# A change to a kernel

A Trainium2 kernel in Tile. Each change is traced through the code before it is run; then its result is given, and at the end why.

## The inputs

From the reference program:

~~~python
D_MODEL = 1024
BATCH = 1
SEQ = 2048
DEPTH = 1
GRID_W = 64
CTX_LEN = 256
N_HEADS = 8
N_KV_HEADS = 2
HEAD_DIM = 64
KV_GROUP = N_HEADS // N_KV_HEADS
ATTN_WIDTH = N_HEADS * HEAD_DIM
KV_WIDTH = N_KV_HEADS * HEAD_DIM
WINDOW = 128
BLOCK = 128
ROPE_THETA = 10000.0
POOL_WINDOWS = (2, 4, 8, 16)
N_POOL_GROUPS = 4
POOL_WIDTH = D_MODEL - ATTN_WIDTH
POOL_GROUP_DIM = POOL_WIDTH // N_POOL_GROUPS
MIX_WIDTH = ATTN_WIDTH + POOL_WIDTH
IN_COLS = ATTN_WIDTH + 2 * KV_WIDTH + POOL_WIDTH
N_EXPERTS = 64
TOP_K = 8
N_EXPERT_GROUPS = 8
EXPERTS_PER_GROUP = N_EXPERTS // N_EXPERT_GROUPS
TOPK_GROUPS = 4
D_EXPERT = 256
D_SHARED = 256
ROUTED_SCALE = 2.5
EXPERT_BLOCK = 128
EPS = 1e-6
kernel_name = "hybrid_window_gqa_pool_moe_dit_layer"
F32 = jnp.float32
_drawn_inputs = setup_inputs
def setup_inputs(seed: int = 0) -> dict:
    key = jax.random.key(seed)
    ks = jax.random.split(key, 24)
    D, L = D_MODEL, DEPTH
    def nrm(k, shape, scale):
        return jax.random.normal(k, shape, F32) * scale
    return {
        "x": nrm(ks[0], (BATCH, SEQ, D), 1.0),
        "c": nrm(ks[1], (BATCH, D), 1.0),
        "ctx": nrm(ks[2], (BATCH, CTX_LEN, D), 1.0),
        "c_ctx": nrm(ks[3], (D,), 1.0),
        "w_ada": nrm(ks[4], (L, D, 6 * D), 0.5 * D ** -0.5),
        "b_ada": nrm(ks[5], (L, 6 * D), 0.02),
        "norm1_g": 1.0 + nrm(ks[6], (L, D), 0.05),
        "norm2_g": 1.0 + nrm(ks[7], (L, D), 0.05),
        "w_in": nrm(ks[8], (L, D, IN_COLS), D ** -0.5),
        "attn_sink": nrm(ks[9], (L, N_HEADS), 0.5),
        "pool_w": nrm(ks[10], (L, N_POOL_GROUPS, POOL_GROUP_DIM, POOL_GROUP_DIM), POOL_GROUP_DIM ** -0.5),
        "pool_scale": 1.0 + nrm(ks[11], (L, POOL_WIDTH), 0.1),
        "w_out": nrm(ks[12], (L, MIX_WIDTH, D), MIX_WIDTH ** -0.5),
        "w_router": nrm(ks[13], (L, D, N_EXPERTS), D ** -0.5),
        "router_bias": nrm(ks[14], (L, N_EXPERTS), 0.01),
        "w_gate": nrm(ks[15], (L, N_EXPERTS, D, D_EXPERT), D ** -0.5),
        "w_up": nrm(ks[16], (L, N_EXPERTS, D, D_EXPERT), D ** -0.5),
        "w_down": nrm(ks[17], (L, N_EXPERTS, D_EXPERT, D), D_EXPERT ** -0.5),
        "ws_gate": nrm(ks[18], (L, D, D_SHARED), D ** -0.5),
        "ws_up": nrm(ks[19], (L, D, D_SHARED), D ** -0.5),
        "ws_down": nrm(ks[20], (L, D_SHARED, D), D_SHARED ** -0.5),
        "final_g": 1.0 + nrm(ks[21], (D,), 0.05),
    }
def setup_inputs(seed=0):
    import zlib
    import numpy as np
    out = dict(_drawn_inputs(seed))
    spreads = {}
    factors = {'attn_sink': 8.0}
    for name, (base, spread) in spreads.items():
        noise = np.random.default_rng([zlib.crc32(name.encode()), seed]).standard_normal(out[name].shape)
        drawn = base * np.exp(spread * noise) if base else spread * noise
        out[name] = __import__('jax').numpy.asarray(drawn.astype(out[name].dtype))
    for name, factor in factors.items():
        out[name] = (out[name] * factor).astype(out[name].dtype)
    return out
~~~

## The kernel

This version passes the check below. Parts that the changes do not touch are left out, as marked.

~~~python
import functools
from contextlib import ExitStack
import numpy as np
import concourse.bass as bass
import concourse.tile as tile
from concourse import mybir
from concourse._compat import with_exitstack
F32 = mybir.dt.float32
F32R = mybir.dt.float32r
BF = mybir.dt.bfloat16
I32 = mybir.dt.int32
AF = mybir.ActivationFunctionType
# ... lines 13 to 16 left out
P = 128
D = 1024
# ... lines 19 to 36 left out
RAWS = 6
# ... lines 38 to 58 left out
    before = np.broadcast_to((g[None, :] < g[:, None]).astype(f).reshape(1, 64), (P, 64))
# ... lines 60 to 78 left out
def layer(ctx: ExitStack, tc, a, rope, cpack, out, stop=99):
    nc = tc.nc
    V, G, A, T, SY = nc.vector, nc.gpsimd, nc.scalar, nc.tensor, nc.sync
    x = a["x"][0]
    dp = ctx.enter_context(tc.tile_pool(name="dscr", bufs=1, space=DRAM))
# ... lines 84 to 93 left out
    const = ctx.enter_context(tc.tile_pool(name="const", bufs=1))
# ... lines 95 to 111 left out
    def init_tables(pool):
        zero = pool.tile([P, D], F32, name="raw")
# ... lines 114 to 120 left out
    def split(hi, lo, src, E=V):
        return (A.activation(hi, src, AF.Copy),
                E.tensor_tensor(lo, src, hi.bitcast(F32), op=OP.subtract))
    def mm3(ps, lh, ll, rh, rl, first=True, last=True):
        T.matmul(ps, lh, rh, start=first, stop=False)
        T.matmul(ps, lh, rl, start=False, stop=False)
        T.matmul(ps, ll, rh, start=False, stop=last)
    def rstd_of(pool, ssq, tag=""):
# ... lines 129 to 138 left out
        for _ in range(3):
# ... lines 140 to 150 left out
    def wait_for(later, earlier):
        tc.add_manual_dep(later.ins, earlier.ins.name, mybir.DependencyInfo(
            mybir.DependencyClass.Sync, mybir.DependencyReason.DATA), reason="room on the queues")
    def by_chunk(ap):
        return ap.rearrange("p (q c) -> p c q", c=8)
    def norm_mod(pool, small, xt, am, bm, name, E=G, store=None, bufs=1, chunked=False):
# ... lines 157 to 159 left out
        if store is not None:
# ... lines 161 to 169 left out
    with ExitStack() as ph:
        wp = ph.enter_context(tc.tile_pool(name="p_w", bufs=1))
        hp = ph.enter_context(tc.tile_pool(name="p_h", bufs=1))
        qp = ph.enter_context(tc.tile_pool(name="p_pool", bufs=1))
        sp = ph.enter_context(tc.tile_pool(name="p_s", bufs=1))
        small = ph.enter_context(tc.tile_pool(name="p_small", bufs=2))
        pq = ph.enter_context(tc.tile_pool(name="p_q", bufs=2, space=PSUM))
        pt = ph.enter_context(tc.tile_pool(name="p_t", bufs=3, space=PSUM))
        pm = ph.enter_context(tc.tile_pool(name="p_m", bufs=1, space=PSUM))
# ... lines 179 to 182 left out
        A.activation(cs, craw, AF.Exp, scale=-1.0)
# ... lines 184 to 191 left out
        def load_x(src):
            xt = hp.tile([P, D], F32, name="xt", bufs=2)
            SY.dma_start(xt, src)
            return xt
        def token_tile(xt, am_, bm_, E=G):
            h = norm_mod(hp, small, xt, am_, bm_, "h", E)
            hh, hl = [], []
            for u in range(2):
# ... lines 200 to 202 left out
                hi = hp.tile([P, 4, P], F32R, name="hh", bufs=4)
                lo = sp.tile([P, 4, P], F32R, name="hl", bufs=4)
                split(hi, lo, ps)
                hh += [hi[:, k] for k in range(4)]
                hl += [lo[:, k] for k in range(4)]
            return hh, hl
        def store_kv(ps_k, ps_v, t0, rp):
# ... lines 210 to 214 left out
            for r in range(2):
                if rp is None:
# ... lines 217 to 225 left out
        with tc.tile_pool(name="p_early", bufs=1, side="right") as ep:
# ... lines 227 to 237 left out
            for m, n in enumerate((2, 3, 0, 1)):
# ... lines 239 to 241 left out
                for j0 in range(0, 8, 2):
                    wa = ep.tile([P, 2, 512], F32, name="wa", bufs=6)
                    SY.dma_start(wa, wada[:, j0:j0 + 2, sl])
                    hi, lo = wih[:, j0:j0 + 2, c0:c0 + 512], wil[:, j0:j0 + 2, c0:c0 + 512]
                    split(hi, lo, wa, G if j0 == 2 else V)
                    for j in range(2):
                        jj = j0 + j
                        T.matmul(ps[:4, :512], cs4[:, :, jj], hi[:, j], start=(jj == 0), stop=False)
                        T.matmul(ps[:4, :512], cs4[:, :, jj], lo[:, j], start=False, stop=(jj == 7))
# ... lines 251 to 256 left out
                half = slice((n % 2) * 512, (n % 2) * 512 + 512)
                for r in range(2):
                    pb = pt.tile([P, 512], F32, name="tr")
                    T.matmul(pb, both[:, r:r + 1].to_broadcast([4, P]), mr, start=True, stop=True)
                    if n >= 2:
                        V.scalar_tensor_tensor((am, amc)[r][:, half], pb, 1.0, ng[:, half], op0=OP.add, op1=OP.mult)
                    else:
                        A.activation((bm, bmc)[r][:, half], pb, AF.Copy)
# ... lines 265 to 280 left out
        with tc.tile_pool(name="p_late", bufs=1, reuse_waits="tile", side="right") as lp:
# ... lines 282 to 322 left out
            def wout_prep(k):
                raw = lp.tile([P, D], F32, name="raw")
                SY.dma_start(raw, a["w_out"][0, k * P:(k + 1) * P, :])
                if k < 4:
                    G.tensor_tensor(raw, raw, g1, op=OP.mult)
                else:
                    for n in range(2):
                        ps = pm.tile([P, 512], F32, name="pp")
                        T.matmul(ps, pwT[:, k - 4, :], raw[:, n * 512:(n + 1) * 512], start=True, stop=True)
                        V.tensor_tensor(raw[:, n * 512:(n + 1) * 512], ps, g1[:, n * 512:(n + 1) * 512],
                                        op=OP.mult)
                hi = lp.tile([P, D], F32R, name="whi")
                lo = lp.tile([P, D], F32R, name="wlo")
                split(hi, lo, raw)
                SY.dma_start(WOd[:, 0, k], hi.bitcast(F32))
                SY.dma_start(WOd[:, 1, k], lo.bitcast(F32))
            def fold_prep():
                pw = lp.tile([P, 4, P], F32, name="raw")
# ... lines 341 to 353 left out
            def pool_sums(ch):
                E = V if ch == 8 else G
                lo, hi, src, o = chunk(ch)
                ln = src.shape[2]
                pw[ch] = qp.tile([P, 4, 280], F32, name="pw", bufs=1)
                for g in range(4):
                    cur = src[:, g, :]
# ... lines 361 to 372 left out
                    assert a0 <= o and a1 >= o + hi - lo
            def pool_diff(ch):
                lo, hi, src, o = chunk(ch)
                n = hi - lo
                sm = pw.pop(ch)
                for h in range(2):
# ... lines 379 to 381 left out
                    for g in range(2):
                        V.scalar_tensor_tensor(d[:, g, :n], sm[:, 2 * h + g, o:o + n], 1.0 / WINDOWS[2 * h + g],
                                               src[:, 2 * h + g, o:o + n], op0=OP.mult, op1=OP.subtract)
                    for edge, c0, p0 in ((0, 0, 0), (8, 8, n - 8)):
                        if ch == edge:
                            ic = cst[:, C_EDGE:C_EDGE + 64].rearrange("p (g c) -> p g c", g=4)[:, gs, c0:c0 + 8]
                            V.tensor_tensor(d[:, :, p0:p0 + 8], sm[:, gs, o + p0:o + p0 + 8], ic, op=OP.mult)
                            V.tensor_tensor(d[:, :, p0:p0 + 8], d[:, :, p0:p0 + 8],
                                            src[:, gs, o + p0:o + p0 + 8], op=OP.subtract)
                    split(do[:, 0, :, :n], do[:, 1, :, :n], d[:, :, :n])
                    SY.dma_start(Dd[:, :, gs, lo:hi], do[:, :, :, :n].bitcast(F32))
# ... lines 393 to 463 left out
    def route(i, h2, idt, hT, wr, rb, small, pst, psm, tag):
# ... lines 465 to 474 left out
        A.activation(sc, pl[:, :NE], AF.Exp, scale=-1.0)
# ... lines 476 to 508 left out
    def dispatch(i, sel, gt, cum, small, psm, tag):
# ... lines 510 to 529 left out
        si = small.tile([P, 8], I32, name="si")
        V.tensor_scalar(si, s8, -1.0, None, op0=OP.add)
# ... lines 532 to 536 left out
        for k in range(8):
            st = G.indirect_dma_start(out=TAB, in_=pay[:, k, :], in_offset=None,
                                      out_offset=bass.IndirectOffsetOnAxis(ap=si[:, k:k + 1], axis=0))
# ... lines 540 to 542 left out
    with ExitStack() as ph:
        ep = ph.enter_context(tc.tile_pool(name="a_e", bufs=1, reuse_waits="tile", side="right"))
        vp_ = ph.enter_context(tc.tile_pool(name="a_vw", bufs=1, reuse_waits="tile", side="right"))
        es_ = ph.enter_context(tc.tile_pool(name="a_es", bufs=1, reuse_waits="tile", side="right"))
        ev = ph.enter_context(tc.tile_pool(name="a_ev", bufs=1, reuse_waits="tile", side="right"))
        np_ = ph.enter_context(tc.tile_pool(name="a_nm", bufs=2, reuse_waits="tile"))
        tp_ = ph.enter_context(tc.tile_pool(name="a_th", bufs=1, reuse_waits="tile"))
        wps = [ph.enter_context(tc.tile_pool(name="a_w%d" % n, bufs=1, reuse_waits="tile")) for n in range(2)]
        vp = ph.enter_context(tc.tile_pool(name="a_v", bufs=1, reuse_waits="tile"))
        lp = ph.enter_context(tc.tile_pool(name="a_l", bufs=1, reuse_waits="tile"))
        small = ph.enter_context(tc.tile_pool(name="a_small", bufs=2, reuse_waits="tile"))
        pss = ph.enter_context(tc.tile_pool(name="a_ss", bufs=2, space=PSUM, reuse_waits="tile"))
        pst = ph.enter_context(tc.tile_pool(name="a_t", bufs=2, space=PSUM, reuse_waits="tile"))
        psm = ph.enter_context(tc.tile_pool(name="a_m", bufs=2, space=PSUM, reuse_waits="tile"))
# ... lines 557 to 590 left out
        live = {}
# ... lines 592 to 596 left out
        def scores(i, kv):
# ... lines 598 to 604 left out
            for j in range(4):
# ... lines 606 to 612 left out
                V.tensor_tensor_reduce(pj[:, :nk], ss[:, CTX:CTX + nk], mk, scale=-HD ** -0.5,
                                       scalar=nsink[:, h:h + 1], op0=OP.add, op1=OP.min,
                                       accum_out=nm[:, j:j + 1])
                A.activation(pj[:, :nk], pj[:, :nk], AF.Exp, bias=nm[:, j:j + 1], scale=-1.0,
                             accum_out=den[:, j:j + 1])
                pr.append(pj)
# ... lines 619 to 623 left out
            for j in range(4):
                A.activation(pr[j][:, :nk], pr[j][:, :nk], AF.Copy, scale=den[:, j:j + 1])
            live[i][kv] = pr
        def values(i, kv):
            vw, nl = live[i]["v"], live[i]["qk"][2]
            if kv == 0:
                live[i]["at"] = (vp.tile([P, 4, P], F32R, name="ath", bufs=2),
                                 vp.tile([P, 4, P], F32R, name="atl", bufs=2))
# ... lines 632 to 645 left out
            lo = tp_.tile([64, 4, P], F32, name="pvl", bufs=2)
            A.activation(lo, pv[64:128], AF.Copy)
            af = tp_.tile([P, 2, P], F32, name="af", bufs=2)
            for r in range(2):
                V.tensor_tensor(af[64 * r:64 * r + 64], pv[0:64, r::2, :], lo[:, r::2, :], op=OP.add)
# ... lines 651 to 657 left out
                lh, ll = (dw[:, 0, k], dw[:, 1, k]) if k < 4 else (ath[:, k - 4], atl[:, k - 4])
                kk = (k + 4) % 8
                mm3(po, lh, ll, wo[n][0][:, kk], wo[n][1][:, kk], k == 0, k == 7)
            tail["add"] = V.tensor_tensor(xt[:, sl], po, xt[:, sl], op=OP.add)
            if n == 1:
                late = i >= NT - 2
                h2 = norm_mod(lp, small, xt, am, bm, *(("xt", V) if i == NT - 1 else ("h2", V if late else G)),
                              (A if late else SY, ACC[i * P:(i + 1) * P, :]), 2 if i == NT - 1 else 1, True)
                (G if late else SY).dma_start(X2[i * P:(i + 1) * P, :], h2)
                live[i]["h2"] = h2
        def routed(i):
            hT = tp_.tile([P, 8, P], F32, name="hT")
            h2 = live.pop(i)["h2"]
            return route(i, h2, ident, hT, wr, rb, small, pst, psm, "mm")
        scores(0, 0)
        for u in (1, 0):
            for n in range(2):
                for m in range(2):
                    wo_in = G.dma_start(wo[n][m][:, 4 * u:4 * u + 4],
                                        WOd[:, m, 4 * u:4 * u + 4, n * 512:n * 512 + 512])
                    wait_for(wo_in, tail["q"])
        SY.dma_start(wr, a["w_router"][0].rearrange("(p k) e -> p k e", p=P))
        SY.dma_start(rb, bcast(a["router_bias"]))
        scores(0, 1)
        for i in range(NT + 1):
            if i + 2 < NT:
                with tc.issue_after(wo_in.ins) if i == 0 else ExitStack():
                    load_qk(i + 2)
            if i + 1 < NT:
                load_v(i + 1)
            if i < NT:
                load_dx(i)
            if i < NT:
                for u in range(2):
                    values(i, u)
                    if i:
                        project(i - 1, u)
                    if i + 1 < NT:
                        scores(i + 1, u)
                    if i >= 2:
                        if u == 0:
                            sg_ = routed(i - 2)
                        else:
                            cum = dispatch(i - 2, *sg_, cum, small, psm, "mm")
            else:
                project(NT - 1, 0)
                project(NT - 1, 1)
        cumc = const.tile([P, NE], BF, name="cumc")
        V.tensor_copy(cumc, cum)
    if stop <= 2:
        return scr
    wgu = (a["w_gate"][0], a["w_up"][0])
    with ExitStack() as ph:
        rawp = ExitStack()
        rp_ = rawp.enter_context(tc.tile_pool(name="m_raw", bufs=1, reuse_waits="tile", side="right"))
        wp = ph.enter_context(tc.tile_pool(name="m_w", bufs=1, reuse_waits="tile"))
        xp = ph.enter_context(tc.tile_pool(name="m_x", bufs=1, reuse_waits="tile"))
        wp2 = ph.enter_context(tc.tile_pool(name="m_w2", bufs=1, reuse_waits="tile"))
        yp = ph.enter_context(tc.tile_pool(name="m_y", bufs=1, reuse_waits="tile"))
        gp = ph.enter_context(tc.tile_pool(name="m_g", bufs=1, reuse_waits="tile"))
        small = ph.enter_context(tc.tile_pool(name="m_small", bufs=3, reuse_waits="tile"))
        psg = ph.enter_context(tc.tile_pool(name="m_pg", bufs=3, space=PSUM, reuse_waits="tile"))
# ... lines 720 to 765 stand in the diff
        def fetch(rows, load):
            xs = []
            for b in range(0, rows, P):
                r = min(P, rows - b)
                xg = gp.tile([P, D], F32R, name="xg", bufs=5)
                xs.append((xg, b, r, load(xg.bitcast(F32), b, r)))
            return xs
        lastx = []
        def transpose_x(xs):
            rows = sum(r for _, _, r, _ in xs)
            parts = []
            for name in ("xh", "xl"):
                if rows <= 256:
                    t = xp.tile([P, 8, 256], F32R, name=name, bufs=3)
                    parts.append([t[:, :4], t[:, 4:]])
                else:
                    parts.append([xp.tile([P, 4, 512], F32R, name=name, bufs=3) for _ in range(2)])
            xh, xl = parts
            def step(xg, b, r, done, u):
                tp = xg.bitcast(F32).rearrange("p (k t) -> p k t", k=8)[:, 4 * u:4 * u + 4, :]
                if not done:
                    tr = pst.tile([P, 4, P], F32R, name="tr")
                    for k in range(4):
                        T.transpose(tr[:, k, :r], xg[:r, (4 * u + k) * P:(4 * u + k + 1) * P], identr[:r, :r])
                    tp = tr.bitcast(F32)[:, :, :r]
                lastx[:] = [split(xh[u][:, :, b:b + r], xl[u][:, :, b:b + r], tp)[1]]
            return (xh, xl), [functools.partial(step, *x, u) for x in xs for u in range(2)]
        def ffn1(rows, xh, xl, gu, steps=()):
            steps = list(steps)
            each = -(-len(steps) // 4)
            def some():
                for _ in range(min(each, len(steps))):
                    steps.pop(0)()
            hh = [yp.tile([P, 512], F32R, name="fhh", bufs=4) for _ in range(2)]
            hl = [yp.tile([P, 512], F32R, name="fhl", bufs=4) for _ in range(2)]
            if rows >= 256:
                sgs = []
                for u in range(2):
                    for f in range(2):
                        ps_ = psg.tile([P, 512], F32, name="g")
                        fs = slice(f * P, (f + 1) * P)
                        for k in range(8):
                            w = gu[u][k // 4]
                            mm3(ps_[:, :rows], w[:, 0, k % 4, fs], w[:, 1, k % 4, fs],
                                xh[k // 4][:, k % 4, :rows], xl[k // 4][:, k % 4, :rows], k == 0, k == 7)
                        some()
                        if u == 0:
                            sg = yp.tile([P, 512], F32, name="sg", bufs=2)
                            A.activation(sg[:, :rows], ps_[:, :rows], AF.Silu)
                            sgs.append(sg)
                        else:
                            V.tensor_tensor(sgs[f][:, :rows], ps_[:, :rows], sgs[f][:, :rows], op=OP.mult)
                            split(hh[f][:, :rows], hl[f][:, :rows], sgs[f][:, :rows])
            else:
                for b in range(0, rows, P):
                    r = min(P, rows - b)
                    pg = psg.tile([P, 2, DE], F32, name="g")
                    for u in range(2):
                        for k in range(8):
                            w = gu[u][k // 4]
                            mm3(pg[:r, u], xh[k // 4][:, k % 4, b:b + r], xl[k // 4][:, k % 4, b:b + r],
                                w[:, 0, k % 4], w[:, 1, k % 4], k == 0, k == 7)
                    sg = yp.tile([P, 512], F32, name="sg", bufs=2)
                    sv = sg[:r, :DE]
                    A.activation(sv, pg[:r, 0], AF.Silu)
                    V.tensor_tensor(sv, pg[:r, 1], sv, op=OP.mult)
                    tp = pst.tile([P, 4, P], F32, name="tr")
                    for f in range(2):
                        T.transpose(tp[:, f, :r], sg[:r, f * P:(f + 1) * P], ident[:r, :r])
                    for f in range(2):
                        split(hh[f][:, b:b + r], hl[f][:, b:b + r], tp[:, f, :r])
            while steps:
                some()
            return hh, hl
        def ffn2(rows, hh, hl, wd, put):
            for b in range(0, rows, P):
                r = min(P, rows - b)
                y = [None]
                for n in range(2):
                    py = psy.tile([P, 512], F32, name="y")
                    for f in range(2):
                        mm3(py[:r], hh[f][:, b:b + r], hl[f][:, b:b + r], wd[f][0][:, n * 512:(n + 1) * 512],
                            wd[f][1][:, n * 512:(n + 1) * 512], f == 0, f == 1)
                    put(b, r, n, py, y)
        def units(rows):
            if rows <= 512:
                return [(0, rows)]
            w = 256 if rows <= 640 else 384
            return [(0, w), (w, rows - w)]
        TV = TAB.rearrange("(e p b) t -> e p (b t)", e=NE, p=P)
        def gather(xg, idx):
            G.indirect_dma_start(out=xg, out_offset=None, in_=X2,
                                 in_offset=bass.IndirectOffsetOnAxis(ap=idx, axis=0))
        def scatter(y, idx):
            G.indirect_dma_start(out=ACC, out_offset=bass.IndirectOffsetOnAxis(ap=idx, axis=0),
                                 in_=y, in_offset=None, compute_op=OP.add)
# ... lines 862 to 868 stand in the diff
                return True
            return load
        def run(work, between, at):
            flat = []
            for si, (raw, us) in enumerate(work):
# ... lines 874 to 883 stand in the diff
            xt[0], steps = transpose_x(xs.pop(0))
            for step in steps:
                step()
            between(0)
            between(1)
            for n, (si, ui, nu, rows, load, put) in enumerate(flat):
                at(n, len(flat))
                flush = at(n + 1, len(flat), True)
                if flush:
                    behind()
                steps = []
                if n and n + 1 < len(flat):
                    xt[n + 1], steps = transpose_x(xs.pop(n + 1))
# ... lines 897 to 905 stand in the diff
                if n + 2 < len(flat):
# ... lines 907 to 917 stand in the diff
                    behind = lambda: None
            behind()
        def shared_put(o):
            def put(b, r, n, py, y):
                if n == 0:
                    y[0] = yp.tile([P, D], F32, name="yo", bufs=2)
                A.activation(y[0][:, n * 512:(n + 1) * 512], py, AF.Copy)
                if n == 1:
                    scatter(y[0], tok[:, (o + b) // P:(o + b) // P + 1])
            return put
        eo_k = const.tile([1, NE], I32, name="eok")
        nov = const.tile([1, 1], I32, name="nov")
        ovt = const.tile([1, 2, 192], I32, name="ovt")
        THR = dp.tile([P, 192], F32, name="THR")
        def sort_experts(sp, cum):
            ec = sp.tile([NE, 68 + 192], F32, name="ec")
            SY.dma_start(ec, cpack[:NE, C_ECOL:C_ECOL + 260])
            item = ec[:, 68:]
            pc = psy.tile([P, 512], F32, name="y")
            T.matmul(pc[:NE, :NE], onesb[:, :NE], cum, start=True, stop=True)
            pc2 = psy.tile([P, 512], F32, name="y")
            T.matmul(pc2[:NE, 0:1], cum, onesb[:, 0:1], start=True, stop=True)
            cv = sp.tile([NE, 2], F32, name="cv")
            V.tensor_copy(cv[:, 0:1], pc2[:NE, 0:1])
            V.tensor_copy(cv[:, 1:2], ec[:, 64:65])
            eq = sp.tile([NE, NE], F32, name="meq")
            V.scalar_tensor_tensor(eq, pc[:NE, :NE], cv[:, 0:1], ec[:, :NE], op0=OP.is_equal, op1=OP.mult)
            rank = sp.tile([NE, 1], F32, name="rank")
            oh = sp.tile([NE, NE], F32, name="oh")
            V.scalar_tensor_tensor(oh, pc[:NE, :NE], cv[:, 0:1], eq, op0=OP.is_gt, op1=OP.add, accum_out=rank)
            V.tensor_scalar(oh, item[:, :NE], rank, None, op0=OP.is_equal)
            po = psy.tile([P, 512], F32, name="y")
            T.matmul(po[:1, :NE], ec[:, 64:65], oh, start=True, stop=True)
            eo = sp.tile([1, NE], I32, name="eo")
            V.tensor_copy(eo, po[:1, :NE])
            ps = psy.tile([P, 512], F32, name="y")
            T.matmul(ps[:NE, 0:2], oh, cv, start=True, stop=True)
            cj = sp.tile([NE, 2], F32, name="cj")
            V.tensor_copy(cj, ps[:NE, 0:2])
            nb = sp.tile([NE, 1], I32, name="nb")
            V.tensor_scalar(nb, cj[:, 0:1], 127.0, None, op0=OP.add)
            V.tensor_scalar(nb, nb, 7, None, op0=OP.logical_shift_right)
            nv = sp.tile([NE, 1], F32, name="nv")
            V.tensor_tensor(nv, nb, ec[:, 66:67], op=OP.subtract)
            ov = sp.tile([NE, 1], F32, name="ov")
            V.scalar_tensor_tensor(ov, cj[:, 0:1], ec[:, 65:66], nv, op0=OP.is_gt, op1=OP.mult)
            ovb = sp.tile([NE, 1], BF, name="ovb")
            V.tensor_copy(ovb, ov)
            pv = psy.tile([P, 512], F32, name="y")
            T.matmul(pv[:NE, 0:1], tri[:NE, :NE], ovb, start=True, stop=True)
            T.matmul(pv[:NE, 1:2], onesb[:NE, :NE], ovb, start=True, stop=True)
            st = sp.tile([NE, 2], F32, name="st")
            V.tensor_copy(st, pv[:NE, 0:2])
            V.tensor_copy(nov, st[0:1, 1:2])
            en = sp.tile([NE, 1], F32, name="en")
            V.tensor_tensor(en, st[:, 0:1], ov, op=OP.add)
            aw = sp.tile([NE, 192], F32, name="aw")
            V.tensor_scalar(aw, item, st[:, 0:1], None, op0=OP.is_ge)
            V.scalar_tensor_tensor(aw, item, en, aw, op0=OP.is_lt, op1=OP.mult)
            vals = sp.tile([NE, 2], F32, name="vals")
            V.tensor_tensor(vals[:, 0:1], ec[:, 66:67], st[:, 0:1], op=OP.subtract)
            V.scalar_tensor_tensor(vals[:, 1:2], vals[:, 0:1], -float(P), ec[:, 65:66], op0=OP.mult, op1=OP.add)
# ... lines 980 to 984 left out
            V.tensor_tensor(ovt[:, 1, :], pb[:1, 0:192], item[0:1], op=OP.add)
            thw = sp.tile([NE, P], F32, name="thw")
            V.tensor_copy(thw, vals[:, 1:2].to_broadcast([NE, P]))
            pth = psy.tile([P, 512], F32, name="y")
            T.matmul(pth[:, 0:192], thw, aw, start=True, stop=True)
            itb = sp.tile([P, 192], F32, name="itb")
            SY.dma_start(itb, cpack[:, C_ITEM:C_ITEM + 192])
            V.scalar_tensor_tensor(itb, itb, -float(P), pth[:, 0:192], op0=OP.mult, op1=OP.add)
            SY.dma_start(THR, itb)
            V.tensor_copy(eo_k, eo)
        rt = ExitStack()
        late = {}
        def between(part):
            if part == 0:
                rp = rt.enter_context(tc.tile_pool(name="m_route", bufs=1, reuse_waits="tile"))
                wr = yp.tile([P, 8, NE], F32, name="fhh", bufs=4)
                SY.dma_start(wr, a["w_router"][0].rearrange("(p k) e -> p k e", p=P))
                rb = rp.tile([P, NE], F32, name="rb")
                SY.dma_start(rb, bcast(a["router_bias"]))
                late["r"] = rp, wr, rb
                late["cum"] = cumc
            if part == 2:
                with tc.tile_pool(name="m_sort", bufs=1, reuse_waits="tile") as sp:
                    sort_experts(sp, late["cum"])
                return
            rp, wr, rb = late["r"]
            i = NT - 2 + part
            h2 = gp.tile([P, D], F32R, name="xg", bufs=5)
            SY.dma_start(h2.bitcast(F32), X2[i * P:(i + 1) * P, :])
            hT = yp.tile([P, D], F32, name="yo", bufs=2).rearrange("p (k t) -> p k t", k=8)
            sel = route(i, h2, identr, hT, wr, rb, rp, pst, psy, "y")
            late["cum"] = dispatch(i, *sel, late["cum"], rp, psy, "y")
            if part == 1:
                cumf = const.tile([P, NE], BF, name="cumc2")
                V.tensor_copy(cumf, late["cum"])
                late["cum"] = cumf
                rt.close()
        def expert_of(j):
            with tc.issue_after(last[0].ins) if last else ExitStack():
                return SY.value_load(eo_k[0:1, j:j + 1], min_val=0, max_val=NE - 1)
        tabs = {}
        def table(n):
            if n < len(order):
                nb = -(-CAPS[order[n]] // P)
                tabs[n] = small.tile([P, 5, 2], F32, name="tb", bufs=8)
                last[:] = [SY.dma_start(tabs[n][:, :nb], TV[bass.ds(expert_of(order[n]), 1)]
                                        .rearrange("o p b -> p (o b)")[:, :2 * nb])]
        def slot(n, j):
            def raw():
                if n == 0:
                    for m in range(3):
                        table(m)
                e = expert_of(j)
                r = raw_weights(wgu[0][bass.ds(e, 1)].rearrange("o (p c) f -> p (o c) f", p=P),
                                wgu[1][bass.ds(e, 1)].rearrange("o (p c) f -> p (o c) f", p=P),
                                a["w_down"][0][bass.ds(e, 1)].rearrange("o (c p) f -> p (o c) f", p=P))
                table(n + 3)
                return r
            us = []
            for o, w in units(CAPS[j]):
                def load(xg, b, r, o=o, n_=n):
                    gather(xg[:r], tabs[n_][:r, (o + b) // P, 0:1].bitcast(I32))
                def put(b, r, n, py, y, o=o, n_=n):
# ... lines 1048 to 1054 stand in the diff
                        scatter(y[0][:r], tabs[n_][:r, q, 0:1].bitcast(I32))
                us.append((w, load, put))
            return raw, us
        order = []
        for j in range(NE // 2):
            order += [j, NE - 1 - j]
        def overflow(sp):
            n_ov = nc.values_load(nov[0:1, 0:1], min_val=0, max_val=192)
            with tc.For_i(0, n_ov, 1) as it:
                e = SY.value_load(ovt[0:1, 0, bass.ds(it, 1)], min_val=0, max_val=NE - 1)
                q = SY.value_load(ovt[0:1, 1, bass.ds(it, 1)], min_val=0, max_val=15)
                tb = sp.tile([P, 2], F32, name="otb")
                SY.dma_start(tb, TV[bass.ds(e, 1)].rearrange("o p (b t) -> p (o b) t", t=2)[:, bass.ds(q, 1), :]
                             .rearrange("p b t -> p (b t)"))
                th = sp.tile([P, 1], F32, name="oth")
                SY.dma_start(th, THR[:, bass.ds(it, 1)])
                pid = sp.tile([P, 2], F32, name="opid")
                G.iota(pid[:, 0:1], pattern=[[0, 1]], base=0, channel_multiplier=1,
                       allow_small_or_imprecise_dtypes=True)
                V.tensor_scalar(pid[:, 1:2], pid[:, 0:1], th, None, op0=OP.is_ge)
                rows = sp.tile([P, 2], F32, name="orow")
                V.tensor_copy(rows[:, 0:1], tb[:, 0:1].bitcast(I32))
                V.tensor_scalar(rows[:, 0:1], rows[:, 0:1], float(S), None, op0=OP.subtract)
                V.tensor_tensor(rows[:, 0:1], rows[:, 0:1], pid[:, 0:1], op=OP.subtract)
                V.tensor_scalar(pid[:, 0:1], pid[:, 0:1], float(S), None, op0=OP.add)
                V.scalar_tensor_tensor(rows[:, 0:1], rows[:, 0:1], pid[:, 1:2], pid[:, 0:1],
                                       op0=OP.mult, op1=OP.add)
                idx = sp.tile([P, 1], I32, name="oidx")
                V.tensor_copy(idx, rows[:, 0:1])
                V.tensor_tensor(rows[:, 1:2], tb[:, 1:2], pid[:, 1:2], op=OP.mult)
                xg = sp.tile([P, D], F32, name="oxg")
                gather(xg, idx[:, 0:1])
                xT = sp.tile([P, 8, P], F32, name="oxT")
                for u in range(2):
                    tp = pst.tile([P, 4, P], F32, name="tr")
                    for k in range(4):
                        T.transpose(tp[:, k, :], xg[:, (4 * u + k) * P:(4 * u + k + 1) * P], ident)
                    A.activation(xT[:, 4 * u:4 * u + 4, :], tp, AF.Copy)
                pg = psg.tile([P, 512], F32, name="g")
                for u in range(2):
                    wg = sp.tile([P, 8, DE], F32, name="owg")
                    SY.dma_start(wg, wgu[u][bass.ds(e, 1)].rearrange("o (p c) f -> p (o c) f", p=P))
                    for k in range(8):
                        T.matmul(pg[:, u * DE:(u + 1) * DE], xT[:, k, :], wg[:, k, :], start=(k == 0),
                                 stop=(k == 7))
                wd = sp.tile([P, 2, D], F32, name="owg")
                SY.dma_start(wd, a["w_down"][0][bass.ds(e, 1)].rearrange("o (c p) f -> p (o c) f", p=P))
                sg = sp.tile([P, DE], F32, name="osg")
                A.activation(sg, pg[:, :DE], AF.Silu)
                V.tensor_tensor(sg, pg[:, DE:], sg, op=OP.mult)
                tp = pst.tile([P, 4, P], F32, name="tr")
                for f in range(2):
                    T.transpose(tp[:, f, :], sg[:, f * P:(f + 1) * P], ident)
                hT_ = sp.tile([P, 2, P], F32, name="ohT")
                V.tensor_copy(hT_, tp[:, :2])
                yo = sp.tile([P, D], F32, name="oyo")
                for n in range(2):
                    py = psy.tile([P, 512], F32, name="y")
                    for f in range(2):
                        T.matmul(py, hT_[:, f, :], wd[:, f, n * 512:(n + 1) * 512],
                                 start=(f == 0), stop=(f == 1))
                    V.scalar_tensor_tensor(yo[:, n * 512:(n + 1) * 512], py, rows[:, 1:2],
                                           g2[:, n * 512:(n + 1) * 512], op0=OP.mult, op1=OP.mult)
                scatter(yo, idx[:, 0:1])
        fin = {}
        def final_load(t, ac=None):
            if ac is None:
                ac = fin["p"].tile([P, D], F32, name="ac", bufs=4)
            SY.dma_start(ac, ACC[t * P:(t + 1) * P, :])
            return ac
        def final_norm(t0, acs):
            n = len(acs)
            ssq = small.tile([P, 2], F32, name="ssq2", bufs=2)
            for k, ac in enumerate(acs):
                sq = fin["p"].tile([P, D], F32, name="sq")
                A.activation(sq, ac, AF.Square, accum_out=ssq[:, k:k + 1])
            r = rstd_of(small, ssq[:, :n], "2" if n == 2 else "")
            for k, ac in enumerate(acs):
                V.scalar_tensor_tensor(ac, ac, r[:, k:k + 1], fin["g"], op0=OP.mult, op1=OP.mult)
                SY.dma_start(out[0, (t0 + k) * P:(t0 + k + 1) * P, :], ac)
        def early_put(b, r, n, py, y):
            if b == 0 and n == 0:
                fin["y"] = wp.tile([P, 2, D], F32, name="gu", bufs=6)
            A.activation(fin["y"][:, b // P, n * 512:(n + 1) * 512], py, AF.Copy)
        def final_put(o):
            def put(b, r, n, py, y):
                t = (o + b) // P
                sl = slice(n * 512, (n + 1) * 512)
                V.tensor_tensor(fin[t][:, sl], py, fin[t][:, sl], op=OP.add)
                if n == 1 and t >= NT - 2:
                    final_norm(t, [fin.pop(t)])
                elif n == 1 and t % 2 == 1:
                    final_norm(t - 1, [fin.pop(t - 1), fin.pop(t)])
                if n == 1 and t == NT - 5:
                    acs = [final_load(4 * SH0 + k) for k in range(2)]
                    for k, ac in enumerate(acs):
                        V.tensor_tensor(ac, ac, fin["y"][:, k], op=OP.add)
                    final_norm(4 * SH0, acs)
            return put
        def at(n, total, ask=False):
            u = n - (total - len(fins))
            if ask:
                return u >= 1
            if u == 1:
                rawp.close()
                with tc.tile_pool(name="o_s", bufs=1, side="right") as sp:
                    overflow(sp)
                fin["p"] = ph.enter_context(tc.tile_pool(name="f_s", bufs=1, reuse_waits="tile", side="right"))
                fin["g"] = fin["p"].tile([P, D], F32, name="fg")
                SY.dma_start(fin["g"], bcast(a["final_g"].rearrange("(o d) -> o d", o=1)))
                for t in range(0, 4 * SH0, 2):
# ... lines 1166 to 1172 stand in the diff
                            fin[NT - 6 + k] = final_load(NT - 6 + k, ac)
        fins = [(256, 1024, early_put), (512, 1280, final_put(1280)), (256, 1792, final_put(1792))]
        work = [(shared_raw, [(512, shared_unit(512 * q), shared_put(512 * q)) for q in range(SH0)])]
        work += [slot(n, j) for n, j in enumerate(order)]
        work += [(shared_raw, [(w, shared_unit(o), put) for w, o, put in fins])]
        run(work, between, at)
    return scr
_INS = ["x", "c", "ctx", "c_ctx", "w_ada", "b_ada", "norm1_g", "norm2_g", "w_in", "attn_sink", "pool_w",
        "pool_scale", "w_out", "w_router", "router_bias", "w_gate", "w_up", "w_down", "ws_gate", "ws_up",
        "ws_down", "final_g"]
def kernel(**inputs):
    import concourse.bacc as _bacc
    from concourse.bass_utils import run_bass_kernel_spmd as _run
    nc = _bacc.Bacc("TRN2", target_bir_lowering=False, num_devices=1)
    arrays, aps = {}, {}
    rope, cpack = shape_constants()
    named = [(n, np.ascontiguousarray(inputs[n])) for n in _INS] + [("rope", rope), ("cpack", cpack)]
    for name, arr in named:
        arrays[f"in_{name}_dram"] = arr
        aps[name] = nc.dram_tensor(f"in_{name}_dram", arr.shape, mybir.dt.from_np(arr.dtype),
                                   kind="ExternalInput").ap()
    out = nc.dram_tensor("out_0_dram", (1, S, D), F32, kind="ExternalOutput").ap()
    with tile.TileContext(nc) as tc:
        layer(tc, aps, aps["rope"], aps["cpack"], out)
    r = _run(nc, [arrays], core_ids=[0])
    return r.results[0]["out_0_dram"]
~~~

## The check

Each version is built for the chip and then run in the instruction-level simulator with its race detector on. The run must end, and the outputs must be finite and agree with the reference within bounds. A version can fail by a data race, a semaphore race, a deadlock, NaN or inf, wrong values, a read of memory that it has not written, or a refusal by the build. The simulator fills memory that was never written with NaN and refuses most reads of bytes that still belong to an earlier tile. Tile gives a tile its slot at its first write; tiles of one tag take their slots in the order in which the code first writes them, while other ready work may be reordered; a deadlock over slots is found when the kernel is built.

## Change 1, to the kernel above

~~~diff
--- before.py
+++ after.py
@@ -720,46 +720,50 @@
         pst = ph.enter_context(tc.tile_pool(name="m_pt", bufs=2, space=PSUM, reuse_waits="tile"))
         psy = ph.enter_context(tc.tile_pool(name="m_py", bufs=3, space=PSUM, reuse_waits="tile"))
         last = []
-        pieces, more_raw = [], []
+        downs, more_room = [], []
         g2 = small.tile([P, D], F32, name="g2", bufs=1)
         identr = small.tile([P, P], F32R, name="identr", bufs=1)
         V.tensor_copy(identr, ident)
         def raw_weights(g_src, u_src, d_src):
-            def piece():
-                pieces.append(1)
-                if len(pieces) % (RAWS + 1) == 0:
-                    if len(pieces) == RAWS + 1:
-                        more_raw.append(rawp.enter_context(tc.tile_pool(name="m_rawx", bufs=1, reuse_waits="tile",
-                                                                        side="right")))
-                    return more_raw[0].tile([P, D], F32, name="rawx", bufs=1)
-                return rp_.tile([P, D], F32, name="raw", bufs=RAWS)
             raws = []
             for src in (g_src, u_src):
                 for half in range(2):
-                    r = piece().rearrange("p (c f) -> p c f", c=4)
-                    SY.dma_start(r, src[:, 4 * half:4 * half + 4, :])
+                    r = rp_.tile([P, D], F32, name="raw", bufs=RAWS).rearrange("p (c f) -> p c f", c=4)
+                    last[:] = [SY.dma_start(r, src[:, 4 * half:4 * half + 4, :])]
                     raws.append(r)
-            for f in range(2):
-                r = piece()
-                last[:] = [SY.dma_start(r, d_src[:, f, :])]
-                raws.append(r)
-            return raws
+            def down():
+                ds = []
+                for f in range(2):
+                    r = rp_.tile([P, D], F32, name="rawd", bufs=2)
+                    last[:] = [SY.dma_start(r, d_src[:, f, :])]
+                    ds.append(r)
+                return ds
+            return raws, down
+        def out_tile(n):
+            if n is not None:
+                downs.append(n)
+                if len(downs) % 3 == 0:
+                    if not more_room:
+                        more_room.append(rawp.enter_context(tc.tile_pool(name="m_yox", bufs=1, reuse_waits="tile",
+                                                                         side="right")))
+                    return more_room[0].tile([P, D], F32, name="yox", bufs=1)
+            return yp.tile([P, D], F32, name="yo", bufs=2)
         def split_weights(raws, ins=None):
             gu = []
-            for r in raws[:4]:
+            for r in raws:
                 w = wp.tile([P, 2, 4, DE], F32R, name="gu", bufs=6)
                 two = split(w[:, 0], w[:, 1], r)
                 if ins is not None:
                     ins.append(two)
                 gu.append(w)
             return [gu[:2], gu[2:]]
-        def split_down(raws):
+        def split_down(raws, scaled):
             wd = []
-            for r in raws[4:6]:
-                if len(raws) > 6:
+            for r in raws:
+                if scaled:
                     V.tensor_tensor(r, r, g2, op=OP.mult)
-                hi = wp2.tile([P, D], F32R, name="wdh", bufs=3)
-                lo = wp2.tile([P, D], F32R, name="wdl", bufs=3)
+                hi = wp2.tile([P, D], F32R, name="wdh", bufs=2)
+                lo = wp2.tile([P, D], F32R, name="wdl", bufs=2)
                 split(hi, lo, r)
                 wd.append((hi, lo))
             return wd
@@ -862,7 +866,7 @@
         def shared_raw():
             return raw_weights(a["ws_gate"][0].rearrange("(p c) f -> p c f", p=P),
                                a["ws_up"][0].rearrange("(p c) f -> p c f", p=P),
-                               a["ws_down"][0].rearrange("(c p) f -> p c f", p=P)) + ["scale"]
+                               a["ws_down"][0].rearrange("(c p) f -> p c f", p=P))
         def shared_unit(o):
             def load(xg, b, r):
                 SY.dma_start(xg, XT[(o + b) // P])
@@ -874,10 +878,16 @@
                 for ui, u in enumerate(us):
                     flat.append((si, ui, len(us)) + u)
             firsts = []
-            raws = {0: work[0][0]()}
+            raws, downs_in = {}, {}
+            def load_weights(s):
+                raws[s], downs_in[s] = work[s][0]()
+            def down_of(s):
+                return split_down(downs_in.pop(s), s in (0, len(work) - 1))
+            load_weights(0)
+            downs_in[0] = downs_in[0]()
             xs = {0: fetch(*flat[0][3:5]), 1: fetch(*flat[1][3:5])}
             SY.dma_start(g2, bcast(MODS[0:1, 5 * D:6 * D]))
-            gus = {0: split_weights(raws[0], firsts)}
+            gus = {0: split_weights(raws.pop(0), firsts)}
             queue_after(tail["square"], firsts[1][0])
             queue_after(tail["add"], firsts[1][1])
             xt = {}
@@ -897,9 +907,10 @@
                 h = ffn1(rows, *xt.pop(n), gus[si], steps)
                 if n == 0:
                     with tc.issue_after(lastx[0].ins):
-                        wds = {0: split_down(raws.pop(0))}
+                        wds = {0: down_of(0)}
                     between(2)
-                    raws[1] = work[1][0]()
+                    load_weights(1)
+                    downs_in[1] = downs_in[1]()
                     xt[1], steps = transpose_x(xs.pop(1))
                     for step in steps:
                         step()
@@ -907,11 +918,15 @@
                     xs[n + 2] = fetch(*flat[n + 2][3:5])
                 if n and not flush:
                     behind()
-                if ui == 0 and si + 1 < len(work):
-                    gus[si + 1] = split_weights(raws[si + 1])
-                    wds[si + 1] = split_down(raws.pop(si + 1))
-                    if si + 2 < len(work):
-                        raws[si + 2] = work[si + 2][0]()
+                if ui == 0:
+                    if si:
+                        wds[si] = down_of(si)
+                        if si + 1 < len(work):
+                            downs_in[si + 1] = downs_in[si + 1]()
+                    if si + 1 < len(work):
+                        gus[si + 1] = split_weights(raws.pop(si + 1))
+                        if si + 2 < len(work):
+                            load_weights(si + 2)
                 behind = functools.partial(ffn2, rows, *h, wds[si], put)
                 if flush:
                     behind()
@@ -1048,7 +1063,7 @@
                     q = (o + b) // P
                     gate = tabs[n_][:r, q, 1:2]
                     if n == 0:
-                        y[0] = yp.tile([P, D], F32, name="yo", bufs=2)
+                        y[0] = out_tile(n_)
                     sl = slice(n * 512, (n + 1) * 512)
                     V.scalar_tensor_tensor(y[0][:r, sl], py[:r], gate, g2[:r, sl], op0=OP.mult, op1=OP.mult)
                     if n == 1:
@@ -1166,7 +1181,7 @@
                     final_norm(t, [final_load(t), final_load(t + 1)])
                     if t == 2:
                         room = [yp.tile([P, D], F32, name="yo", bufs=2) for _ in range(2)]
-                        room += [wp2.tile([P, D], F32, name=t, bufs=3) for t in ("wdh", "wdl")]
+                        room += [fin["p"].tile([P, D], F32, name="room", bufs=2) for _ in range(2)]
                         more = wp.tile([P, 2, D], F32, name="gu", bufs=6)
                         room += [more[:, 0], more[:, 1]]
                         for k, ac in enumerate(room):
~~~

### Trace

1. Hunks in order.
 (a) `raw_weights` loses `piece()` and the `rawx` pool. Gate and up halves take tag `raw` (bufs=RAWS=6). Down halves take a new tag `rawd` (bufs=2) through a deferred closure `down`. `last` is now set after raw DMAs too.
 (b) `out_tile` is new. Every third expert output goes to `yox` (bufs=1) in a late pool `m_yox`.
 (c) `split_weights` iterates over all raws. `split_down` takes a `scaled` flag, and `wdh`/`wdl` go from 3 buffers to 2.
 (d) `shared_raw` drops the `"scale"` marker.
 (e) `run` gains `load_weights`, `down_of` and the dict `downs_in`. The down split moves from trip si-1 to trip si.
 (f) The expert `put` calls `out_tile(n_)`.
 (g) Two of the six `room` tiles move from `wdh`/`wdl` to tag `room` (bufs=2) in `fin["p"]`.

2. Names and return shapes. `work[s][0]()` must yield a pair. `shared_raw` returns `raw_weights(...)`, which ends in `return raws, down`. `slot.raw` keeps `r = raw_weights(...)`, runs `table(n + 3)` and, since the `raw` body is otherwise untouched, returns the pair. `raws[s], downs_in[s] = ...` unpacks it. `raws[0]` has four tiles, so `firsts[1][0]` still exists. `downs_in[0] = downs_in[0]()` replaces the closure by its list of two tiles before `down_of(0)` pops it. No name is read unset here.

3. Is every down list materialised before its `down_of`?
 Trip n=0 does `wds = {0: down_of(0)}`, then `load_weights(1)` and `downs_in[1] = downs_in[1]()`. With si=0, the `if si:` branch is skipped, `gus[1]` is split and `load_weights(2)` leaves a closure in `downs_in[2]`.
 At si=1, ui=0: `down_of(1)` pops a list, `downs_in[2]()` issues the DMAs, `gus[2]` is split, and weights 3 are loaded.
 At si=64: `down_of(64)`, `downs_in[65]()`, `gus[65]`; si+2=66 is not below len(work)=66, so nothing more is loaded.
 At si=65: only `down_of(65)`. Every index appears once, in order.

4. Scaling. Formerly only shared weights had a seventh element. Now `s in (0, len(work) - 1)` gives 0 and 65, exactly the two `shared_raw` entries. `g2` is loaded in `run` before either. Experts still multiply by `g2` in `put`. The values agree.

5. Can `wdh` with two slots jam? One `split_down` takes both `wdh` and both `wdl` slots, so set si waits for every reader of set si-1. The last reader is the `behind` for the last unit of si-1. At the first unit of si, `if n and not flush: behind()` precedes `wds[si] = down_of(si)`. For shared 0 with units n=0 and n=1, `behind` of n=1 runs in trip n=2, just before `down_of(1)`. For the last set, n=total-3: there `flush` is true because `at(n+1)` has u=1, and the top of that trip already ran `behind()`. A two-unit expert calls `down_of` only at ui=0, so its second unit reads the same pair. All readers come before the reuse, so there is no cycle.

6. `rawd`, two slots. Set si+1 is issued straight after `down_of(si)`, whose splits are the last readers of set si. At n=0 the same holds for 0 and 1. That split waits on ffn2 of si-1, which needs nothing from the later DMA.

7. `raw`, six slots, four per set. Set 0 takes slots 0-3, set 1 takes 4, 5, 0, 1, set 2 takes 2, 3, 4, 5. The second half of set 2 waits for the first two splits of `gus[1]`. Those need `gu` slots: six, of which `gus[0]` holds four, leaving two free. In the middle, the last two splits of `gus[si+1]` wait for ffn1 of si's last unit, which depends on x fetched with tables already loaded. Could the edge from `issue_after(last[0].ins)` close a loop? The table load queued behind raw set si+2 is for slot index si+4, while the fetch of `flat[n + 2]` in these trips reaches at most slot index si+1, loaded earlier. No loop forms.

8. The deferred closure keeps `e` alive into the next trip. Could many values pile up, or a later load overwrite it? Order on SY: `e` of si+2, four raw DMAs (the fourth in `last`), the table value queued after it, the table DMA in `last`. In the next trip come the two down DMAs with `e`, the second in `last`, and only then `expert_of` for the following set, ordered after it. So two values, the expert's and the table's, overlap. `value_load` gives a value per call and registers are allocated by the layer below; nothing printed rewrites `e`.

9. `yox`. `put` passes the slot index, never None, so calls 3, 6, ... take `yox`. Both halves `sl` write `[:r]`, and `scatter(y[0][:r], ...)` reads just those rows, so no unwritten bytes are read. A reuse waits for the scatter, a tracked access. The two halves of one block share `y`, so one tile serves both. The operands are SBUF F32 with PSUM `py`: one PSUM tensor input, legal by the Trainium skill's PSUM page.

10. Pool nesting. `m_yox` is entered on `rawp` with side right, on top of `m_raw`, during an expert's ffn2. `m_route` and `m_sort` were closed at n=0. `rawp.close()` happens at u==1, n=total-2; the last expert's `put` ran at the top of n=total-3 and `down_of(65)` in that same trip. Nobody touches `raw`, `rawd` or `yox` afterwards.

11. Space, in 4096-byte tiles per partition.
 At sort time: before 6 raw + 6 wd = 12; now 6+2+4 = 12.
 In steady state: before 7+6 = 13; now 9+4 = 13.
 At the end: before `f_s` held ac 4, sq 1, fg 1 = 6, plus 6 wd = 12; now 8+4 = 12.
 During overflow `rawp` is closed, and the left side is two tiles smaller. The sum never grows.

12. `room` tiles. `fin["p"]` exists before the loop over t. The two tiles are distinct slots, written by `final_load` before `final_put` adds to them. The two `yo` tiles and one `gu` are taken as before; no later tile takes a `yo` slot, because the final puts take no `yo` tile. The `gu` count is `gus[65]` 4, `fin["y"]` 1, `more` 1: six. Some lines of this loop are left out; the visible ones pair six tiles with `NT - 6 + k`.

13. Weighing. The riskiest new access is `down_of(si)` writing the only two `wdh`/`wdl` slots; `if n and not flush: behind()` just above it, and the flush call, close it. Second is the held `e`, bounded by `last[:]` on the down DMAs. No fault was met, so the forecast is a pass, with leftover doubt on scheduler behaviour over slots.

Verdict before the run: it passes the check (chance of passing: 86 in 100).

### Result

The version passed the check. It also gave the right result on a Trainium2 chip.

## Why change 1 passed

A near version deadlocked:

~~~text
DeadlockException: Deadlock detected!
Tile wdh_28376 (needed by I-28381, InstDMACopy from kernel.py::1138) is waiting for a slot of tag 'wdh' (without tag= or offset=, a tile's tag is its name) of pool 'm_w2' (bufs=2); all of that tag's slots are held by wdh_28139, wdh_28144.
Tile wdl_28377 (needed by I-28382, InstDMACopy from kernel.py::1138) is waiting for a slot of tag 'wdl' (without tag= or offset=, a tile's tag is its name) of pool 'm_w2' (bufs=2); all of that tag's slots are held by wdl_28140, wdl_28145.
[cut]
~~~

From that version to this one:

~~~diff
--- before.py
+++ after.py
@@ -1182,5 +1182,5 @@
                     if t == 2:
                         room = [yp.tile([P, D], F32, name="yo", bufs=2) for _ in range(2)]
-                        room += [wp2.tile([P, D], F32, name=t, bufs=2) for t in ("wdh", "wdl")]
+                        room += [fin["p"].tile([P, D], F32, name="room", bufs=2) for _ in range(2)]
                         more = wp.tile([P, 2, D], F32, name="gu", bufs=6)
                         room += [more[:, 0], more[:, 1]]
~~~

The weak place is the end of the kernel. `at` fills `room` in the trip where `u == 1`, `n = total-2`. `wds[65]` then holds two `wdh` and two `wdl` tiles, and the `ffn2` calls of the last two units, which the code writes later, still read them.

The change cuts both tags to `bufs=2`, so no slot is spare. The line that keeps this right is `room += [fin["p"].tile([P, D], F32, name="room", bufs=2) for _ in range(2)]`: the two tiles get slots of their own.

The near version differs only in that line, taking `wp2` tiles `"wdh"` and `"wdl"`. Its message shows `wdh_28376` and `wdl_28377`, each needed by an `InstDMACopy`, with all slots held by two tiles each. Those copies are `final_load(NT - 6 + k, ac)`, the only DMA that writes tiles of these tags, and the holders are likely the pair from `down_of(65)`.

The cycle is likely this: `final_put` adds into `fin[t]`, so it needs the loads; the loads need a slot; the slot is freed only by the last matmuls, which wait for `final_put` to free the three `psy` slots.

The rule comes from the message: a tile's first write waits while all its tag's slots are held. In the earlier kernel `bufs=3` left a third slot of each tag free. The chip run also gave the right result.

The trace in hindsight. Step 12 decided it: the `room` tiles are "distinct slots" in `fin["p"]`. It never says why `wdh` and `wdl` could no longer serve, and step 5 tests two slots only for reuse by `split_down`; step 13 names that reuse as the main risk, so the real one is only partly covered.

Step 10 is false in "`m_route` and `m_sort` were closed at n=0": `rt.close()` runs in `between(1)`, before the loop's first trip; only `m_sort` closes in trip 0.

The counts in steps 3, 7 and 11 hold on recount. The pass settles the doubt about scheduler behaviour over slots for this build. Step 12 is false in "Some lines of this loop are left out": the diff's last hunk and the line `fin[NT - 6 + k] = final_load(NT - 6 + k, ac)` print the whole loop, and they bear out the pairing of the six `room` tiles.

To carry over. When a change cuts a tag's `bufs`, list every place that takes a tile of that tag, including late borrowers such as `room`, and check which holders still have readers written after the borrower's first write.
